# A change to a kernel

A Trainium2 kernel in raw Bass. Each change is traced through the code before it is run; then its result is given, and at the end why.

## The inputs

From the reference program:

~~~python
D_MODEL = 1024
BATCH = 1
SEQ = 128
DEPTH = 1
DEC_BATCH = 1
DEC_SEQ = 2048
PAST_LEN = 128
GRID_W = 64
D_MIX = D_MODEL
D_RNN = D_MIX // 2
D_HY = D_MIX - D_RNN
N_RNN_HEADS = 8
RNN_HEAD_DIM = D_RNN // N_RNN_HEADS
RG_CONV_W = 4
RG_C = 8.0
HY_CONV_W = 3
HY_ORDER = 2
HY_BANDS = 16
HY_EMB = 1 + 2 * HY_BANDS
HY_FH = 64
HY_DECAY_TARGET = 1e-2
HY_DECAY_PCT_SHORT = 0.3
HY_DECAY_PCT_LONG = 1.5
D_FF = ((8 * D_MODEL // 3 + 127) // 128) * 128
FFN_CONV_W = 3
D_IN = 2 * D_RNN + 3 * D_HY
N_MOD = 6
EPS = 1e-6
kernel_name = 'hymba_rglru_hyena_prefix_dit_step'
~~~

The reference program's inputs, by name, type and shape:

~~~text
x_prompt: float32 [1, 128, 1024]
x_sample: float32 [1, 2048, 1024]
state_rglru: float32 [1, 1, 2, 512]
c: float32 [1, 1024]
c_ctx: float32 [1024]
w_ada: float32 [1, 1024, 6144]
b_ada: float32 [1, 6144]
g_norm1: float32 [1, 1024]
g_norm2: float32 [1, 1024]
w_in: float32 [1, 1024, 2560]
rg_conv_w: float32 [1, 4, 512]
rg_conv_b: float32 [1, 512]
rg_gate_w: float32 [1, 2, 2, 8, 64, 64]
rg_gate_b: float32 [1, 2, 2, 512]
rg_a: float32 [1, 2, 512]
hy_conv_w: float32 [1, 3, 1536]
hy_conv_b: float32 [1, 1536]
hf_w1: float32 [1, 33, 64]
hf_b1: float32 [1, 64]
hf_w2: float32 [1, 64, 64]
hf_b2: float32 [1, 64]
hf_w3: float32 [1, 64, 2048]
hf_freq: float32 [1, 2, 64]
hy_bias: float32 [1, 2, 512]
g_rnn_out: float32 [1, 512]
g_hy_out: float32 [1, 512]
w_out: float32 [1, 1024, 1024]
w_up: float32 [1, 1024, 5632]
ffn_conv_w: float32 [1, 3, 3, 2816]
ffn_conv_b: float32 [1, 2816]
w_down: float32 [1, 2816, 1024]
g_final: float32 [1024]
~~~

## The kernel

This version passes the check below. Parts that the changes do not touch are left out, as marked.

~~~python
import math
from contextlib import ExitStack
import numpy as np
import concourse.bass as bass
from concourse import mybir
from concourse.alu_op_type import AluOpType as ALU
F32 = mybir.dt.float32
F32R = mybir.dt.float32r
ACT = mybir.ActivationFunctionType
P = 128
D_MODEL = 1024
KM = D_MODEL // P
SEQ_LAT, SEQ_CTX = 2048, 128
T = SEQ_LAT + SEQ_CTX
# ... lines 15 to 18 left out
D_FF = 2816
KF = D_FF // P
# ... lines 21 to 28 left out
TOKEN_BLOCKS = [(0, 448), (448, 448), (896, 448), (1344, 448), (1792, 384)]
NB = len(TOKEN_BLOCKS)
# ... lines 31 to 33 left out
POS_BLOCKS = [(s, min(512, POS - s)) for s in range(0, POS, 512)]
# ... lines 35 to 67 left out
def norm_semaphores(sem):
    names = ["x_loaded0", "x_loaded1", "x_loaded2", "squared", "folded", "summed", "mean_ready", "inverse_ready", "root_ready",
             "rstd_ready", "scaled_ready", "hi_ready", "lo_ready"]
# ... lines 71 to 91 left out
def norm_wait(engine, nb, name, count):
    engine.wait_ge(nb["sems"][name], nb["start"][name] + count)
# ... lines 94 to 101 left out
def norm_scalar(nc, act, nb, shift, xh):
# ... lines 103 to 113 left out
    def high(b, k):
        s, w = NORM_BLOCKS[b]
        m = LAT if s < CTX_AT else CTX
        n = KM * b + k
        norm_wait(act, nb, "scaled_ready", n + 1)
        scaled = nb["scaled"][:, n % SCALED_SLOTS, :w]
        if shift is None:
            hi = nc.scalar.activation(xh[:, k, s:s + w], scaled, ACT.Copy)
        else:
            hi = nc.scalar.activation(xh[:, k, s:s + w], scaled, ACT.Identity, bias=shift[:, k, m:m + 1])
        norm_inc(hi, nb, "hi_ready")
# ... lines 125 to 129 left out
    for b in range(NNB):
        for k in range(KM):
# ... lines 132 to 134 left out
            high(b, k)
            if b + 1 < NNB and k == 5:
                root(b + 1)
def norm_vector(nc, dve, nb, scale, shift, xh, xl):
# ... lines 139 to 147 left out
    def scaled(b, k):
# ... lines 149 to 153 left out
        if n >= SCALED_SLOTS:
            norm_wait(dve, nb, "lo_ready", n - SCALED_SLOTS + 1)
# ... lines 156 to 158 left out
    def low(b, k):
        s, w = NORM_BLOCKS[b]
        m = LAT if s < CTX_AT else CTX
        n = KM * b + k
        norm_wait(dve, nb, "hi_ready", n + 1)
        value, hi = nb["scaled"][:, n % SCALED_SLOTS, :w], xh[:, k, s:s + w].bitcast(F32)
        if shift is None:
            lo = nc.vector.tensor_tensor(xl[:, k, s:s + w], value, hi, ALU.subtract)
        else:
            lo = nc.vector.scalar_tensor_tensor(out=xl[:, k, s:s + w], in0=value, scalar=shift[:, k, m:m + 1],
                                                in1=hi, op0=ALU.add, op1=ALU.subtract)
        norm_inc(lo, nb, "lo_ready")
    inverse(0)
    lag = SCALED_SLOTS - 2
    for n in range(KM * NNB + lag):
        if n < KM * NNB:
            scaled(n // KM, n % KM)
        if n >= lag:
            low((n - lag) // KM, (n - lag) % KM)
# ... lines 178 to 196 left out
def norm_tensor(pe, nb, ones, ident, first_product):
# ... lines 198 to 222 left out
    for b in range(NNB):
        if b + 1 < NNB:
            spread(b + 1)
        if sum(TOKEN_BLOCKS[done]) <= 256 * b:
# ... lines 227 to 230 left out
    for i in range(done, NB):
        first_product(i)
def wait_for_block(pe, nb, i):
    norm_wait(pe, nb, "lo_ready", KM * -(-sum(TOKEN_BLOCKS[i]) // 256))
def weight_buffers(sb, sem, zero, tag):
    return {
        "zero": zero[:].unsqueeze(2).broadcast_to([P, KM, P]),
        "whole": sb(tag + "_w_whole", [P, KM, P], F32),
        "hi": sb(tag + "_w_hi", [P, 2, KM, P], F32R),
        "lo": sb(tag + "_w_lo", [P, 2, KM, P], F32R),
        "loaded": sem(f"{tag}_w_loaded"),
        "hi_ready": sem(f"{tag}_w_hi_ready"),
# ... lines 243 to 252 stand in the diff
                            ALU.subtract).then_inc(wb["ready"], 1)
def norm_and_weight_splits(nc, pool, nb, wb, units, zeroed=None, zero_ready=None):
    for b in range(NNB):
        norm_gpsimd(nc, pool, nb, b)
        if b in (0, 3):
            weight_split(nc, pool, wb, b // 3, b // 3, first=True)
    if zeroed is not None:
        norm_wait(pool, nb, "summed", NNB)
        nc.gpsimd.memset(zeroed[:], 0.0).then_inc(zero_ready, 1)
    with pool.Fori(1, units // 2) as pair:
        for u in range(2):
            weight_split(nc, pool, wb, pair * 2 + u, u)
def product_block(pe, out, wb, u, xh, xl, s, w):
# ... lines 266 to 270 left out
    last.then_inc(wb["block_done"], 1)
def modulation(nc, sem, d, keep):
# ... lines 273 to 278 left out
    SLOTS = 8
    with ExitStack() as ctx:
# ... lines 281 to 310 left out
        with nc.Block() as block:
# ... lines 312 to 430 left out
            def _(pool):
# ... lines 432 to 437 left out
                for n, (layer, b) in enumerate(flat):
                    pool.wait_ge(counted, n + 1)
                    count = turns[:, n % SLOTS, :POS_BLOCKS[b][1]]
                    nc.gpsimd.tensor_scalar(count, count, -round_magic, None, ALU.add).then_inc(turns_done, 1)
                pool.wait_ge(filled, FILLED["act_c"])
            @block.tensor
            def _(pe):
# ... lines 445 to 455 left out
                for n, (layer, b) in enumerate(flat):
# ... lines 457 to 459 left out
                    if layer == 1:
                        pe.wait_ge(sine_done, flat.index((0, b)) + 1)
# ... lines 462 to 472 left out
def in_proj(nc, sem, d, keep):
    with ExitStack() as ctx:
# ... lines 475 to 499 left out
        wb = weight_buffers(sb, sem, keep["zero"], "in")
# ... lines 501 to 522 left out
        with nc.Block() as block:
            @block.sync
            def _(sp):
# ... lines 526 to 538 left out
                sp.wait_ge(wb["ready"], 1)
# ... lines 540 to 544 left out
                for n in range(N_IN):
# ... lines 546 to 552 left out
                    if n + 2 < N_IN:
                        sp.wait_ge(wb["ready"], n + 2)
# ... lines 555 to 568 left out
            def _(act):
                def evict(n):
                    kind, _ = UNITS[n]
                    if kind == "y":
                        if stores_before(n):
                            act.wait_ge(result_stored, 16 * stores_before(n))
                        for b, (s, w) in enumerate(TOKEN_BLOCKS):
                            act.wait_ge(wb["block_done"], n * NB + b + 1)
                            nc.scalar.activation(result[:, s:s + w], banks[:, b, :w],
                                                 ACT.Gelu_apprx_tanh).then_inc(bank_free, 1)
                        act.wait_ge(bank_free, n * NB + NB)
# ... lines 580 to 585 left out
                    for b, (s, w) in enumerate(TOKEN_BLOCKS):
                        act.wait_ge(wb["block_done"], n * NB + b + 1)
# ... lines 588 to 592 left out
                def gates(ct, direction):
                    job = 2 * ct + direction
                    root = (forward_h, backward_h)[direction]
                    if direction:
                        act.wait_ge(input_ready, job)
                    elif ct:
                        act.wait_ge(mixed_stored, 16 * ct)
                    for gate in range(2):
                        at = gb0 + (2 * direction + gate) * CT + ct
                        for b, (s, w) in enumerate(TOKEN_BLOCKS):
                            n = gate_number(ct, direction, gate, b)
                            act.wait_ge(gate_mm, n + 1)
                            if gate == 0:
                                to = root[:, s:s + w]
                            elif direction == 0:
                                to = gated_x[:, s:s + w]
                            else:
                                to = gate_i[:, b % 2, :w]
                                if ct * NB + b >= 2:
                                    act.wait_ge(x_gated, ct * NB + b - (b >= 2) * 1 if b >= 2 else ct * NB)
                            nc.scalar.activation(to, norm_banks[:, n % 3, :w], ACT.Sigmoid,
                                                 bias=params[:, at:at + 1]).then_inc(gate_done, 1)
                    at = direction * CT + ct
                    act.wait_ge(gate_done, gate_number(ct, direction, 1, 0))
                    if job:
                        act.wait_ge(scanned, 2 * job)
                    nc.scalar.activation(decay, root, ACT.Exp, scale=keep["nsp8"][:, at:at + 1]).then_inc(decay_done, 1)
                    act.wait_ge(decay_done, 2 * job + 1)
                    nc.scalar.activation(root, root, ACT.Tanh, scale=keep["sp4"][:, at:at + 1]).then_inc(decay_done, 1)
                    act.wait_ge(decay_done, 2 * job + 2)
                    nc.scalar.activation(root, root, ACT.Sqrt).then_inc(root_done, 1)
# ... lines 624 to 630 left out
            def _(dve):
                own = Steps(dve, tap_done)
                def convolve(n):
                    kind, tile = UNITS[n]
                    channel, first_tap, y = (tile, 0, x) if kind == "x" else (CT + tile, 1, result)
                    dve.wait_ge(bank_free, n * NB + NB)
# ... lines 637 to 658 left out
                def scan(ct, direction):
# ... lines 660 to 667 left out
                    else:
                        dve.wait_ge(x_gated, NB * (ct + 1))
# ... lines 670 to 715 left out
            def _(pe):
                def first_product(b):
                    s, w = TOKEN_BLOCKS[b]
                    if b == 0:
                        pe.wait_ge(wb["ready"], 1)
                    wait_for_block(pe, nb, b)
                    product_block(pe, banks[:, b, :w], wb, 0, xh, xl, s, w)
                def unit(n):
                    pe.wait_ge(wb["ready"], n + 1)
                    for b, (s, w) in enumerate(TOKEN_BLOCKS):
                        pe.wait_ge(bank_free, (n - 1) * NB + b + 1)
# ... lines 727 to 772 left out
def hyena(nc, sem, d, keep, finished):
    with ExitStack() as ctx:
# ... lines 775 to 785 left out
        gates = sb("hy_gates", [P, T])
# ... lines 787 to 826 left out
        with nc.Block() as block:
            @block.sync
            def _(sp):
# ... lines 830 to 842 left out
                def load_gates(ct, order):
                    sp.dma_start(gates[:], d["pre"][ct + (1 + order) * CT]).then_inc(gates_loaded, 16)
# ... lines 845 to 893 left out
            def _(pe):
                def batch(stage, j, ct, order, turn, f_turn):
# ... lines 896 to 929 left out
                    elif stage == "turn_back":
                        if j == 0:
                            pe.wait_ge(out["first"], turn * 8 + 8)
# ... lines 933 to 1046 left out
            def _(act):
                def batch(stage, j, ct, order, turn, f_turn):
# ... lines 1049 to 1051 left out
                    if stage == "turn_rows":
                        act.wait_ge(mm[stage], turn * 4 + j + 1)
                        nc.scalar.activation(rows[:, 4 * j:4 * j + 4].rearrange("p q c -> p (q c)"), bank,
                                             ACT.Copy).then_inc(out[stage], 1)
# ... lines 1056 to 1062 left out
                    elif stage == "f_first":
                        act.wait_ge(mm[stage], f_turn * 8 + j + 1)
                        nc.scalar.activation(
                            f_by_channel[:, :, 8 * j:8 * j + 8].rearrange("p r (q b) -> p r q b", b=2),
                            filtered.rearrange("p (q r b) -> p r q b", q=4, b=2), ACT.Copy).then_inc(out[stage], 1)
                    elif stage == "second":
# ... lines 1069 to 1074 left out
                        nc.scalar.activation(to[0:64], bank[64:128], ACT.Copy)
                        nc.scalar.activation(to[64:128], bank[0:64], ACT.Copy).then_inc(swap_ready, 1)
                    elif stage == "back1":
                        act.wait_ge(mm[stage], turn * 8 + j + 1)
                        nc.scalar.activation(spectrum_c[:, 8 * j:8 * j + 8, :].rearrange("p r b -> p (r b)"), bank,
                                             ACT.Copy).then_inc(out[stage], 1)
                    elif stage == "f_second":
                        act.wait_ge(mm[stage], f_turn * 8 + j + 1)
                        to = f_re[:, 4 * j:4 * j + 4].rearrange("p q c -> p (q c)")
                        nc.scalar.activation(to[0:64], filtered[0:64], ACT.Copy)
                        last = nc.scalar.activation(to[64:128], filtered[0:64], ACT.Copy).then_inc(re_ready, 1)
                        if j == 0:
                            act.wait_ge(re_ready, f_turn * 9 + 1)
                            nc.scalar.activation(f_re[96:97, 0], filtered[96:97, 0:P], ACT.Copy).then_inc(re_ready, 1)
                    elif stage == "ctx_turn":
                        act.wait_ge(mm[stage], turn + 1)
                        nc.scalar.activation(ctx_rows[:], ctx_bank[:, 0, :P], ACT.Copy).then_inc(out[stage], 1)
                    elif stage == "ctx_filter":
                        act.wait_ge(mm[stage], f_turn + 1)
                        nc.scalar.activation(ctx_f[:, 0], ctx_bank[:, 0, 0:P], ACT.Copy)
                        nc.scalar.activation(ctx_f[:, 1], ctx_bank[:, 0, P:2 * P], ACT.Copy)
                        nc.scalar.activation(ctx_f[:, 2], ctx_bank[:, 0, 0:P], ACT.Copy).then_inc(ctx_copied, 1)
                        act.wait_ge(ctx_copied, f_turn * 2 + 1)
                        nc.scalar.activation(ctx_f[0:1, 2], ctx_f[0:1, 1], ACT.Copy).then_inc(ctx_copied, 1)
                        act.wait_ge(ctx_copied, f_turn * 2 + 2)
                        nc.scalar.activation(ctx_f[0:1, 1], ctx_f[0:1, 1], ACT.Copy, scale=0.0).then_inc(out[stage], 1)
                    elif stage == "ada":
# ... lines 1102 to 1104 left out
                        nc.scalar.activation(ada_rows[:], ada_sums, ACT.Copy).then_inc(out[stage], 1)
                each_turn(act, batch)
            @block.gpsimd
            def _(pool):
# ... lines 1109 to 1113 left out
                def batch(stage, j, ct, order, turn, f_turn):
# ... lines 1115 to 1120 left out
                    elif stage == "back2":
# ... lines 1122 to 1126 left out
                        nc.gpsimd.tensor_tensor(view(z[:, :SEQ_LAT]), gated[:, j % 2].rearrange("p (m b) -> p m b", b=8),
                                                view(gates[:, :SEQ_LAT]), ALU.mult).then_inc(out[stage], 1)
                each_turn(pool, batch)
            @block.vector
            def _(dve):
                def batch(stage, j, ct, order, turn, f_turn):
                    at = CONV_CHAIN.index((stage, j)) if (stage, j) in CONV_CHAIN else 0
                    bank = conv_bank[:, at % 4, :]
                    filtered = filter_bank[:, FILTER_CHAIN.index((stage, j)) % 3] if (stage, j) in FILTER_CHAIN else None
# ... lines 1136 to 1158 left out
                    elif stage == "taps":
                        if turn is None:
# ... lines 1161 to 1208 left out
                    elif stage == "ctx_back":
# ... lines 1210 to 1214 left out
                        nc.vector.tensor_tensor(z[:, CTX_AT:], ctx_tmp[:, 0], gates[:, CTX_AT:],
# ... lines 1216 to 1232 left out
def taps_done(turn):
    return 2 * CT if isinstance(turn, int) and turn == 2 * CT - 1 else turn + 2
def f_order(order, turn):
    return 0 if turn is None else 1 - order
# ... lines 1237 to 1243 stand in the diff
        last = pe.matmul(bank[:, n * P:n * P + P], column(n).broadcast_to([P, P]), ident[:], start=True, stop=True)
    return last
def out_and_up(nc, sem, d, keep, finished):
    pitch = GRID_W + 2
    with ExitStack() as ctx:
# ... lines 1249 to 1251 left out
        xh_first, xl_first = (sb(q + "_first", [P, DIRECT, KM, P], F32R) for q in ("xh2", "xl2"))
# ... lines 1253 to 1256 left out
        xn = sb("normed", [P, 4, KM, P])
        columns_o, columns_x = sb("out_columns", [P, 2, 2]), sb("up_columns", [P, 1])
        banks = ctx.enter_context(nc.psum_tensor("out_up_banks", [P, 8, 512], F32))
        wb = weight_buffers(sb, sem, keep["zero"], "up")
# ... lines 1261 to 1267 left out
        xh_rest, xl_rest = (sb(q + "_rest", [P, TT - DIRECT, KM, P], F32R) for q in ("xh2", "xl2"))
        def in_tile(first, rest, t):
            return first[:, t] if t < DIRECT else rest[:, t - DIRECT]
        def in_block(first, rest, b, k):
            start, count = UP_BLOCKS[b]
            if start < DIRECT:
                return first[:, start:start + count, k]
            return rest[:, start - DIRECT:start - DIRECT + count, k]
# ... lines 1276 to 1278 left out
        factor_bank, gate_bank = banks[:, 0:5], banks[:, 5:7]
# ... lines 1280 to 1285 left out
        r_out, h_out, gated, added = (sem("out_" + q) for q in ("r_scaled", "h_added", "gated", "x_added"))
        x_loaded = [sem(f"residual_loaded{u}") for u in range(3)]
        x_stored = [sem(f"x1_stored{u}") for u in range(3)]
        x_squared, x_mean, x_root, x_rstd, x_scaled, x_turned = (sem("up_x_" + q) for q in (
            "squared", "mean", "root", "rstd", "scaled", "turned"))
        lower_ready, upper_ready = sem("normed_lower_ready"), sem("normed_upper_ready")
        xn_stored = [sem(f"normed_stored{u}") for u in range(2)]
        xn_loaded = [sem(f"normed_loaded{u}") for u in range(4)]
        hi_ready, lo_ready = sem("up_x_hi_ready"), sem("up_x_lo_ready")
        line_filled, grid_filled, tap_done = sem("line_filled"), sem("grid_filled"), sem("up_tap_done")
        gate_out, factor_free, conv_ready, gelu_ready, h_ready, h_stored = (
            sem("up_" + q) for q in ("gate_out", "factor_free", "conv_ready", "gelu_ready", "h_ready", "h_stored"))
        params, mod, ident, ones = (keep[q] for q in ("params", "mod", "ident", "ones"))
        shift, scale = mod[:, SHIFT2:SHIFT2 + KM, :], keep["scale2"]
        go0, fw0, fb0 = PARAMS["go"][0], PARAMS["ffn_w"][0], PARAMS["ffn_b"][0]
# ... lines 1301 to 1308 stand in the diff
        with nc.Block() as block:
            @block.sync
            def _(sp):
                def load_w(k):
# ... lines 1313 to 1321 left out
                def load_x(t):
                    if t >= 3:
                        sp.wait_ge(x_scaled, t - 2)
                        sp.wait_ge(x_stored[t % 3], 16 * (t // 3))
                    sp.dma_start(x[:, t % 3], d["x_rows"][t]).then_inc(x_loaded[t % 3], 16)
                def store_x(t):
# ... lines 1328 to 1334 stand in the diff
                    if t >= DIRECT + 2:
                        sp.wait_ge(xn_stored[t % 2], 16 * ((t - DIRECT) // 2))
# ... lines 1337 to 1349 stand in the diff
                load_o(1)
                for k in range(2, KM):
                    load_w(k)
                    if k < 5:
                        load_x(k - 2)
                for t in range(TT + 1):
                    if t + 2 < TT:
                        load_o(t + 2)
                    if t:
                        store_x(t - 1)
                    if 3 <= t + 2 < TT:
                        load_x(t + 2)
# ... lines 1362 to 1377 stand in the diff
                        sp.wait_ge(wb["ready"], f * 2 + u)
                        sp.dma_start(wb["whole"][:], d["w_up"][f * 2 + u]).then_inc(wb["loaded"], 16)
                    sp.wait_ge(h_ready, f)
                    sp.dma_start(d["hidden_ff"][f - 1], h[:]).then_inc(h_stored, 16)
                sp.wait_ge(h_ready, KF)
                sp.dma_start(d["hidden_ff"][KF - 1], h[:]).then_inc(h_stored, 16)
                sp.wait_ge(h_stored, 16 * (KF + 1))
                for u in range(3):
                    sp.wait_ge(x_stored[u], 16 * len(range(u, TT, 3)))
            @block.scalar
            def _(act):
                def split_w(k):
                    act.wait_ge(out_w_loaded[k % 2], 16 * (k // 2 + 1))
                    nc.scalar.activation(w_hi[:, k], w_whole[:, k % 2], ACT.Copy,
                                         scale=params[:, go0 + k:go0 + k + 1]).then_inc(out_w_hi, 1)
                def split_o(t):
                    if t < TT:
# ... lines 1395 to 1397 left out
                        nc.scalar.activation(oh[:, t % 2], o[:, t % 2], ACT.Copy).then_inc(o_hi, 1)
# ... lines 1399 to 1405 left out
                def scale_r(t, n):
                    if t < TT:
# ... lines 1408 to 1411 left out
                        nc.scalar.activation(flat[:, t % 2, 512 * n:512 * n + 512], acc[:, (4 * t + n) % 5], ACT.Copy,
                                             scale=columns_o[:, t % 2, 0:1]).then_inc(r_out, 1)
                def square_x(t):
                    act.wait_ge(added, t + 1)
                    if t:
                        act.wait_ge(x_scaled, t)
# ... lines 1418 to 1421 left out
                def scale_x(t):
                    act.wait_ge(x_rstd, t + 1)
                    nc.scalar.activation(flat[:, t % 2], x[:, t % 3], ACT.Copy, scale=columns_x[:]).then_inc(x_scaled, 1)
                def lower(t):
                    m, slot = which(t), xn_slot(t)
                    act.wait_ge(x_turned, t + 1)
                    if t >= DIRECT + 4:
                        act.wait_ge(xn_stored[t % 2], 16 * ((t - 4 - DIRECT) // 2 + 1))
                    elif t >= 4:
                        act.wait_ge(lo_ready, t - 3)
                    for k in range(KM // 2):
                        last = nc.scalar.activation(xn[:, slot, k], turned_banks[:, 0, k * P:k * P + P], ACT.Identity,
                                                    bias=shift[:, k, m:m + 1], scale=scale[:, k, m:m + 1])
                    last.then_inc(lower_ready, 1)
                def high(t, again=False):
                    if again:
                        n = t - DIRECT
                        act.wait_ge(xn_loaded[n % 4], 16 * (n // 4 + 1))
                        if t == DIRECT:
                            act.wait_ge(acc_done, 4 * TT)
# ... lines 1442 to 1451 stand in the diff
                            if m == LAT:
                                y = at // GRID_W + 1
                                last = nc.scalar.activation(grid[:, y:y + width // GRID_W, 1:1 + GRID_W],
                                                            source.rearrange("p (y x) -> p y x", x=GRID_W), ACT.Copy)
                            else:
                                last = nc.scalar.activation(line[:, 1:1 + SEQ_CTX], source, ACT.Copy)
                        last.then_inc(gate_out, 1)
                    act.wait_ge(conv_ready, f + 1)
                    nc.scalar.activation(h[:], h[:], ACT.Gelu_apprx_tanh).then_inc(gelu_ready, 1)
# ... lines 1461 to 1467 left out
                for n in range(2):
                    nc.scalar.activation(gate[:, LAT, 512 * n:512 * n + 512], acc[:, 2 * n], ACT.Copy)\
                      .then_inc(gate_copied, 1)
                for t in range(TT + 1):
# ... lines 1472 to 1479 left out
                    if t == TT:
                        for again in range(DIRECT, DIRECT + 3):
                            high(again, True)
                    if t:
                        lower(t - 1)
                        if t - 1 < DIRECT:
# ... lines 1486 to 1497 stand in the diff
                    pool.wait_ge(o_hi, t + 1)
                    if t >= 2:
                        pool.wait_ge(acc_done, 4 * (t - 1))
# ... lines 1501 to 1514 left out
                for t in range(TT):
                    split_o(t)
                    if t == 9:
                        weight_split(nc, pool, wb, 0, 0, first=True)
                    if t == 12:
# ... lines 1520 to 1526 stand in the diff
            def _(pe):
                def statistics(t):
                    if t < TT:
# ... lines 1530 to 1535 left out
                def turn(t):
                    pe.wait_ge(x_scaled, t + 1)
                    if t:
                        pe.wait_ge(lower_ready, t)
                        pe.wait_ge(upper_ready, t)
# ... lines 1541 to 1544 left out
                def accumulate(t, which_half, n):
                    a = 4 * t + 2 * which_half + n
                    if a >= 5:
                        before, i = divmod(a - 5, 4)
                        if i < 2:
                            pe.wait_ge(r_out, 2 * before + i + 1)
                        else:
                            pe.wait_ge(h_out, 2 * before + i - 1)
# ... lines 1553 to 1562 left out
                def product(out, b, u):
                    first, count = UP_BLOCKS[b]
                    out = out[:, :count * P].rearrange("p (t n) -> p t n", n=P)
                    parts = [(wb["hi"], xh_first, xh_rest), (wb["hi"], xl_first, xl_rest), (wb["lo"], xh_first, xh_rest)]
                    for k in range(KM):
                        for j, (weight, value, rest) in enumerate(parts):
                            last = pe.matmul(out, weight[:, u, k], in_block(value, rest, b, k),
                                             start=(k == 0 and j == 0), stop=(k == KM - 1 and j == 2))
                    last.then_inc(wb["block_done"], 1)
                def gates(f, u):
                    for b in range(NB):
                        pe.wait_ge(gate_out, f * NB + max(2, b + 1))
                        product(gate_bank[:, b % 2], b, u)
# ... lines 1576 to 1582 left out
                for t in range(TT):
                    pe.wait_ge(o_hi, t + 1)
                    pe.wait_ge(o_lo, t + 1)
                    accumulate(t, 0, 0)
                    accumulate(t, 0, 1)
                    accumulate(t, 1, 0)
                    statistics(t + 1)
# ... lines 1590 to 1608 stand in the diff
                    pe.wait_ge(wb["ready"], f * 2 + 2)
                    for b in range(NB):
                        pe.wait_ge(factor_free, (f - 1) * NB + (b + 1))
                        product(factor_bank[:, b], b, 1)
            @block.vector
            def _(dve):
# ... lines 1615 to 1635 left out
                def add_h(t, n):
                    at = flat[:, t % 2, 512 * n:512 * n + 512]
                    dve.wait_ge(acc_done, 4 * t + n + 3)
                    dve.wait_ge(r_out, 2 * t + n + 1)
                    nc.vector.scalar_tensor_tensor(out=at, in0=acc[:, (4 * t + 2 + n) % 5],
                                                   scalar=columns_o[:, t % 2, 1:2], in1=at,
                                                   op0=ALU.mult, op1=ALU.add).then_inc(h_out, 1)
                def residual(t):
                    dve.wait_ge(h_out, 2 * t + 2)
# ... lines 1645 to 1648 left out
                def upper(t):
                    m, slot = which(t), xn_slot(t)
                    dve.wait_ge(x_turned, t + 1)
                    if t >= DIRECT + 4:
                        dve.wait_ge(xn_stored[t % 2], 16 * ((t - 4 - DIRECT) // 2 + 1))
                    elif t >= 4:
                        dve.wait_ge(hi_ready, t - 3)
                    for k in range(KM // 2, KM):
                        at = (k - KM // 2) * P
# ... lines 1658 to 1666 stand in the diff
                for n in range(2):
                    nc.vector.tensor_copy(gate[:, CTX, 512 * n:512 * n + 512], acc[:, 2 * n + 1]).then_inc(gate_copied, 1)
                for k in range(KM):
                    split_w(k)
# ... lines 1671 to 1674 left out
                for t in range(TT + 1):
                    if t:
                        rstd_x(t - 1)
                    if t < TT:
                        add_h(t, 0)
                    mean_o(t + 1)
# ... lines 1681 to 1687 stand in the diff
                            low(t - 1)
                    if t < TT:
# ... lines 1690 to 1698 stand in the diff
                    for n, (dy, dx) in enumerate(taps):
                        weight = params[:, bass.ds(f + (fw0 + n * KF), 1)]
                        y = h[:, :SEQ_LAT].rearrange("p (y x) -> p y x", x=GRID_W)
                        window = grid[:, dy:dy + GRID_H, dx:dx + GRID_W]
                        if n == 0:
                            last = nc.vector.tensor_scalar(y, window, weight, params[:, bass.ds(f + fb0, 1)],
                                                           ALU.mult, ALU.add)
                        else:
                            last = nc.vector.scalar_tensor_tensor(out=y, in0=window, scalar=weight, in1=y,
                                                                  op0=ALU.mult, op1=ALU.add)
                        if dy == 1:
                            y, window = h[:, CTX_AT:], line[:, dx:dx + SEQ_CTX]
                            if dx == 0:
                                last = nc.vector.tensor_scalar(y, window, weight, params[:, bass.ds(f + fb0, 1)],
                                                               ALU.mult, ALU.add)
                            else:
                                last = nc.vector.scalar_tensor_tensor(out=y, in0=window, scalar=weight, in1=y,
                                                                      op0=ALU.mult, op1=ALU.add)
                        if n < len(taps) - 1:
                            own.done(last)
                            own.wait()
                        else:
                            last.then_inc(conv_ready, 1)
# ... lines 1722 to 1735 stand in the diff
    with ExitStack() as ctx:
        def sb(name, shape, dt=F32):
            return ctx.enter_context(nc.sbuf_tensor(name, shape, dt))
        WIDE = 3 * P
        wh, wl = sb("down_hi", [P, KF, D_MODEL], F32R), sb("down_lo", [P, KF, D_MODEL], F32R)
# ... lines 1741 to 1746 left out
        banks = ctx.enter_context(nc.psum_tensor("down_banks", [P, 8, 512], F32))
# ... lines 1748 to 1758 left out
        steps = [(g, k) for g in range(len(DOWN_GROUPS)) for k in range(KF)]
        CTX_SPREAD, LAT_SPREAD = 3, 1
        def tokens(g):
            first, count = DOWN_ORDER[DOWN_GROUPS[g][0]], len(DOWN_GROUPS[g])
            if g == 0:
                return [(0, (TT - 1) * P, P), (P, 0, 2 * P)]
            return [(0, first * P, count * P)]
        def width(g):
            return len(DOWN_GROUPS[g]) * P
        def h_count(slot, n):
            return 16 * sum(len(tokens(steps[i][0])) for i in range(slot, n + 1, 3))
        def wait_for_step(engine, n):
            g, k = steps[n]
            if k == KF - 1:
# ... lines 1773 to 1777 left out
        with nc.Block() as block:
            @block.sync
            def _(sp):
# ... lines 1781 to 1797 left out
                for k in range(KF):
                    load_w(k)
                    load_h(k)
                sp.wait_ge(w_ready, KF)
                for i in range(4):
                    load_x(i)
                for n in range(KF, len(steps)):
# ... lines 1805 to 1817 left out
            def _(pe):
                pair = banks.rearrange("p (s n) c -> p s (n c)", n=2)
                spread_columns(pe, pair[:, 3], lambda i: mod[:, GATE2 + i, CTX:CTX + 1], ident, KM).then_inc(spread, 1)
                spread_columns(pe, pair[:, 2], lambda i: params[:, gf0 + i:gf0 + i + 1], ident, KM).then_inc(spread, 1)
                for n, (g, k) in enumerate(steps):
# ... lines 1823 to 1825 left out
                    for at, i in enumerate(DOWN_GROUPS[g]):
# ... lines 1827 to 1836 left out
                        for half in range(2):
                            cols = slice(512 * half, 512 * half + 512)
                            for j, (v, weight) in enumerate(((hh, wh), (hh, wl), (hl, wh))):
                                last = pe.matmul(banks[:, 2 * slot + half], v[:, n % 2, at * P:at * P + P],
                                                 weight[:, k, cols], start=(k == 0 and j == 0),
                                                 stop=(k == KF - 1 and j == 2))
                        if k == KF - 1:
                            last.then_inc(tile_done, 1)
                    if k < KF - 1:
                        last.then_inc(k_done, 1)
                    if g == 0 and k == 0:
                        pe.wait_ge(copied, 4)
                        spread_columns(pe, pair[:, 3], lambda i: mod[:, GATE2 + i, LAT:LAT + 1], ident, KM).then_inc(spread, 1)
            @block.scalar
            def _(act):
                def split_w(k):
                    act.wait_ge(w_loaded[k % 3], 16 * (k // 3 + 1))
                    nc.scalar.activation(wh[:, k], x[:, k % 3], ACT.Copy).then_inc(w_hi, 1)
                def h_high(n):
# ... lines 1856 to 1859 left out
                    nc.scalar.activation(hh[:, n % 2, :width(g)], h[:, n % 3, :width(g)], ACT.Copy).then_inc(h_hi, 1)
# ... lines 1861 to 1869 left out
                for half in range(2):
                    nc.scalar.activation(gain[:, 512 * half:512 * half + 512], banks[:, 4 + half], ACT.Copy).then_inc(copied, 1)
                for k in range(KF):
                    split_w(k)
                    h_high(k)
                for n in range(KF, len(steps)):
# ... lines 1876 to 1885 left out
            def _(dve):
# ... lines 1887 to 1924 left out
                for k in range(KF):
                    split_w(k)
                    h_low(k)
                for n in range(KF, len(steps)):
# ... lines 1929 to 1939 left out
def latent_tables():
    b = np.arange(64)
    first, filter_first = np.zeros((32, 4, 32, 2, 4)), np.zeros((64, 2, 32, 2, 2))
    for k in range(32):
        re = unit_root(b * k, 64).real
        im = unit_root(b * k, 64).imag if k else unit_root(b * 32, 64).real
        for q in range(4):
            first[:, q, k, 0, q], first[:, q, k, 1, q] = re[:32], im[:32]
# ... lines 1948 to 1973 left out
    return (first.reshape(P, 256), filter_first.reshape(P, P), second.reshape(32, P, P).transpose(1, 0, 2),
            back1.reshape(32, P, P).transpose(1, 0, 2), back2.reshape(P, 64))
def context_tables():
# ... lines 1977 to 1980 left out
    forward = np.stack([re, im], 1).reshape(2, P, 2, P)
# ... lines 1982 to 1984 left out
    return forward.transpose(1, 0, 2, 3), np.stack([back_re, back_im], 1)
def filter_tables():
# ... lines 1987 to 1991 left out
    for rt in range(ROW_TILES):
# ... lines 1993 to 2001 left out
        feats[:, rt * P:rt * P + P] = np.concatenate([t[:, None], np.cos(angle), np.sin(angle)], 1).T
        row = np.exp(-t[:, None] * deltas[None, :])
        row[n == length] = 0.0
        decay[:, :, rt, :] = row.reshape(P, CT, P).transpose(1, 0, 2)
# ... lines 2006 to 2034 left out
def columns(a):
    a = np.asarray(a)
    return np.ascontiguousarray(a.reshape(-1, P).T)
def pad_column(a):
    return np.concatenate([np.asarray(a), np.zeros_like(a)], -1)
def units(w, order=None):
    k, n = w.shape
    u = w.reshape(k // P, P, n // P, P).transpose(2, 1, 0, 3)
    return np.ascontiguousarray(u if order is None else u[order])
def layout(x_prompt, x_sample, state_rglru, c, c_ctx, w_ada, b_ada, g_norm1, g_norm2, w_in, rg_conv_w, rg_conv_b,
           rg_gate_w, rg_gate_b, rg_a, hy_conv_w, hy_conv_b, hf_w1, hf_b1, hf_w2, hf_b2, hf_w3, hf_freq, hy_bias,
           g_rnn_out, g_hy_out, w_out, w_up, ffn_conv_w, ffn_conv_b, w_down, g_final):
# ... lines 2047 to 2049 left out
    conv_w = np.concatenate([rg_conv_w[0], np.concatenate([np.zeros((1, 3 * D_HY), f32), hy_conv_w[0]], 0)], 1)
    parts = {
        "g1": columns(g_norm1[0]), "g2": columns(g_norm2[0]), "gf": columns(g_final),
        "go": np.concatenate([columns(g_rnn_out[0]), columns(g_hy_out[0])], 1),
        "cw": np.ascontiguousarray(conv_w.reshape(4, N_CONV, P).transpose(2, 1, 0)).reshape(P, 4 * N_CONV),
        "cb": np.concatenate([columns(rg_conv_b[0]), columns(hy_conv_b[0])], 1),
        "gate_b": columns(rg_gate_b[0]), "rg_a": columns(rg_a[0]), "h0": columns(state_rglru[0, 0]),
        "hy_b": columns(hy_bias[0]), "ffn_w": columns(ffn_conv_w[0]), "ffn_b": columns(ffn_conv_b[0]),
        "mlp_b": columns(np.concatenate([pad_column(hf_b1[0]), pad_column(hf_b2[0])])),
        "mlp_f": columns(pad_column(hf_freq[0])), "ada_b": columns(b_ada[0][ADA_EARLY:]),
    }
    first, filter_first, second, back1, back2 = latent_tables()
    ctx_forward, ctx_back = context_tables()
    feats, decay = filter_tables()
    up = units(w_up[0])
    arrays = {
        "xT": np.concatenate([x_sample[0], x_prompt[0]], 0).T.reshape(KM, P, T),
        "x_rows": np.concatenate([x_sample[0], x_prompt[0]], 0).reshape(TT, P, D_MODEL),
        "cond": np.stack([c[0].reshape(KM, P), c_ctx.reshape(KM, P)], -1).transpose(1, 0, 2),
        "params": np.concatenate([parts[name] for name in PARAMS], 1),
        "ada_bias": np.stack([b_ada[0], b_ada[0]])[:, :ADA_EARLY],
        "w_ada": w_ada[0][:, :ADA_EARLY].reshape(KM, P, -1, 512).transpose(2, 1, 0, 3),
        "w_ada_late": w_ada[0][:, ADA_EARLY:].reshape(KM, P, LATE_TILES, P).transpose(2, 1, 0, 3),
        "w_in": units(w_in[0], order_in),
        "gate_w": rg_gate_w[0].reshape(4, CT, 2, 64, 64).transpose(1, 2, 3, 0, 4),
# ... lines 2075 to 2081 stand in the diff
        "back2_table": back2.astype(f32), "ctx_forward_table": ctx_forward.astype(f32),
        "ctx_back_table": ctx_back.astype(f32),
    }
    return {name: np.ascontiguousarray(a) for name, a in arrays.items()}
SCRATCH = {"pre": [N_IN - CT, P, T], "mixed": [KM, P, T], "x1": [TT, P, D_MODEL], "normed": [TT, P, KM, P], "hidden_ff": [KF, P, T], "hidden": [HY_FH, POS]}
OUTPUTS = {"y": [TT, P, D_MODEL], "states": [P, CT, 2]}
def kernel(**inputs):
# ... lines 2089 to 2098 left out
    y = r.results[0]["y_out"].reshape(T, D_MODEL)
    states = r.results[0]["states_out"].transpose(2, 1, 0).reshape(1, 1, 2, D_RNN)
    return (np.ascontiguousarray(y[SEQ_LAT:])[None], np.ascontiguousarray(y[:SEQ_LAT])[None],
            np.ascontiguousarray(states))
~~~

## The check

Each version is built for the chip and then run in the instruction-level simulator with its race detector on. The run must end, and the outputs must be finite and agree with the reference within bounds. A version can fail by a data race, a semaphore race, a deadlock, NaN or inf, wrong values, a read of memory that it has not written, or a refusal by the build. The simulator fills memory that was never written with NaN and refuses most reads of bytes that still belong to an earlier tile. The race detector takes semaphore waits and drains, with what follows from them, as order. Queue order serves between TensorE's matmuls and transposes, except in the row-tile case below; on another engine it does not order a compute instruction's write after an earlier compute instruction's read, whatever the distance. It also counts as data races, when nothing orders them, two engines on one PSUM bank and 32-partition quadrant, reads included; two matmuls from different row tiles of one tiling mode into one bank and quadrant; and two Pool instructions in which different Q7 cores both read or both write the same 16 partitions, the cores being counted from each operand's start partition. A wait on an engine's compute instruction covers its earlier compute instructions. Most reads of SBUF or PSUM bytes last written under another tensor's name are refused, padding included.

## Change 1, to the kernel above

~~~diff
--- before.py
+++ after.py
@@ -243,10 +243,10 @@
         "ready": sem(f"{tag}_w_ready"),
         "block_done": sem(f"{tag}_block_done"),
     }
-def weight_split(nc, pool, wb, n, u, first=False):
+def weight_split(nc, pool, wb, n, u, first=False, free=None):
     pool.wait_ge(wb["loaded"], n * 16 + 16)
     if not first:
-        pool.wait_ge(wb["block_done"], (n - 1) * NB)
+        pool.wait_ge(wb["block_done"], (n - 1) * NB if free is None else free)
     nc.gpsimd.tensor_tensor(wb["hi"][:, u], wb["whole"][:], wb["zero"], ALU.add).then_inc(wb["hi_ready"], 1)
     pool.wait_ge(wb["hi_ready"], n + 1)
     nc.gpsimd.tensor_tensor(wb["lo"][:, u], wb["whole"][:], wb["hi"][:, u].bitcast(F32),
@@ -1237,7 +1237,10 @@
 def f_ct(order, turn, ct):
     return 0 if turn is None else ct + order
 TT = T // P
-DIRECT = 4
+DIRECT, KEPT = 4, TT - 2
+GATE, FACTOR = 0, 1
+FIRST_BLOCKS = [(FACTOR, 0), (GATE, 0), (FACTOR, 1)] + [(GATE, b) for b in range(1, 5)]\
+    + [(FACTOR, b) for b in range(2, 5)]
 UP_BLOCKS = [(0, 4), (4, 4), (8, 4), (12, 3), (15, 2)]
 def spread_columns(pe, bank, column, ident, tiles):
     for n in range(tiles):
@@ -1301,8 +1304,19 @@
         taps = [(dy, dx) for dy in range(3) for dx in range(3)]
         def which(t):
             return CTX if t == TT - 1 else LAT
-        def xn_slot(t, again=False):
-            return (TT + t - DIRECT if again else t) % 4
+        def xn_slot(t):
+            return t % 4
+        def reloaded(t):
+            n = (t - DIRECT) % 4
+            if n % 2:
+                return x[:, 2 if n == 1 else 0].rearrange("p (k c) -> p k c", c=P)
+            return xn[:, 1 if n == 0 else 2]
+        def normed(t):
+            return reloaded(t) if DIRECT <= t < KEPT else xn[:, xn_slot(t)]
+        def block_count(f, unit, b):
+            if isinstance(f, int):
+                return FIRST_BLOCKS.index((unit, b)) + 1
+            return f * 2 * NB + (unit * NB + b + 1)
         def block_parts(b):
             first, count = UP_BLOCKS[b]
             return segments(first * P, count * P)
@@ -1328,7 +1342,7 @@
                     sp.wait_ge(added, t + 1)
                     sp.dma_start(d["x1"][t], x[:, t % 3]).then_inc(x_stored[t % 3], 16)
                 def store_xn(t):
-                    if t < DIRECT:
+                    if t < DIRECT or t >= KEPT:
                         return
                     sp.wait_ge(lower_ready, t + 1)
                     sp.wait_ge(upper_ready, t + 1)
@@ -1337,13 +1351,17 @@
                     sp.dma_start(d["normed"][t], xn[:, xn_slot(t)]).then_inc(xn_stored[t % 2], 16)
                 def load_xn(t):
                     n = t - DIRECT
-                    if n < 4:
-                        s = TT - 4 + n
-                        sp.wait_ge(xn_stored[s % 2], 16 * ((s - DIRECT) // 2 + 1))
-                    else:
+                    if n >= 4:
                         sp.wait_ge(hi_ready, t - 3)
                         sp.wait_ge(lo_ready, t - 3)
-                    sp.dma_start(xn[:, xn_slot(t, True)], d["normed"][t]).then_inc(xn_loaded[n % 4], 16)
+                    elif n % 2:
+                        s = 14 + n // 2
+                        sp.wait_ge(x_scaled, s + 1)
+                        sp.wait_ge(x_stored[s % 3], 16 * (s // 3 + 1))
+                    else:
+                        s = 13 + n // 2
+                        sp.wait_ge(xn_stored[s % 2], 16 * ((s - DIRECT) // 2 + 1))
+                    sp.dma_start(reloaded(t), d["normed"][t]).then_inc(xn_loaded[n % 4], 16)
                 load_w(0)
                 load_o(0)
                 load_w(1)
@@ -1362,16 +1380,14 @@
                     if t >= 2:
                         store_xn(t - 2)
                     if t == TT - 1:
-                        load_xn(DIRECT)
+                        for again in range(DIRECT, DIRECT + 4):
+                            load_xn(again)
                     if t == 8:
                         sp.dma_start(wb["whole"][:], d["w_up"][0]).then_inc(wb["loaded"], 16)
                     if t == 11:
                         sp.wait_ge(wb["ready"], 1)
                         sp.dma_start(wb["whole"][:], d["w_up"][1]).then_inc(wb["loaded"], 16)
-                load_xn(DIRECT + 1)
-                load_xn(DIRECT + 2)
-                store_xn(TT - 1)
-                for t in range(DIRECT + 3, TT):
+                for t in range(DIRECT + 4, KEPT):
                     load_xn(t)
                 with sp.Fori(1, KF) as f:
                     for u in range(2):
@@ -1442,10 +1458,10 @@
                     else:
                         act.wait_ge(lower_ready, t + 1)
                         act.wait_ge(upper_ready, t + 1)
-                    nc.scalar.activation(in_tile(xh_first, xh_rest, t), xn[:, xn_slot(t, again)], ACT.Copy).then_inc(hi_ready, 1)
-                def tile(f, gate_unit):
+                    nc.scalar.activation(in_tile(xh_first, xh_rest, t), normed(t), ACT.Copy).then_inc(hi_ready, 1)
+                def tile(f):
                     for b in range(NB):
-                        act.wait_ge(wb["block_done"], f * 2 * NB + (gate_unit * NB + b + 1))
+                        act.wait_ge(wb["block_done"], block_count(f, GATE, b))
                         start = UP_BLOCKS[b][0] * P
                         for at, width, m in block_parts(b):
                             source = gate_bank[:, b % 2, at - start:at - start + width]
@@ -1486,12 +1502,12 @@
                             high(t - 1)
                 act.sem_inc(gate_out, 2)
                 for t in range(DIRECT + 3, TT):
-                    high(t, True)
+                    high(t, t < KEPT)
                 act.wait_ge(line_filled, 1)
                 act.wait_ge(grid_filled, 1)
-                tile(0, 1)
+                tile(0)
                 with act.Fori(1, KF) as f:
-                    tile(f, 0)
+                    tile(f)
             @block.gpsimd
             def _(pool):
                 def split_o(t):
@@ -1520,7 +1536,9 @@
                         weight_split(nc, pool, wb, 1, 1, first=True)
                 pool.wait_ge(gated, TT)
                 nc.gpsimd.memset(grid[:], 0.0).then_inc(grid_filled, 1)
-                with pool.Fori(1, KF) as pair:
+                for u in range(2):
+                    weight_split(nc, pool, wb, 2 + u, u, free=max(block_count(0, u, b) for b in range(NB)))
+                with pool.Fori(2, KF) as pair:
                     for u in range(2):
                         weight_split(nc, pool, wb, pair * 2 + u, u)
             @block.tensor
@@ -1590,19 +1608,20 @@
                     if t:
                         turn(t - 1)
                     accumulate(t, 1, 1)
-                pe.wait_ge(wb["ready"], 1)
-                for b in range(NB):
-                    first, count = UP_BLOCKS[b]
-                    pe.wait_ge(lo_ready, first + count)
-                    pe.wait_ge(r_out, 2 * TT)
-                    pe.wait_ge(h_out, 2 * TT - (b in (0, 1)) * 1)
-                    product(factor_bank[:, b], b, 0)
-                    if b == 0:
+                pe.wait_ge(wb["ready"], 2)
+                for unit, b in FIRST_BLOCKS:
+                    pe.wait_ge(lo_ready, sum(UP_BLOCKS[b]))
+                    if unit == FACTOR:
+                        pe.wait_ge(r_out, 2 * TT)
+                        pe.wait_ge(h_out, 2 * TT - (b in (0, 1)) * 1)
+                        product(factor_bank[:, b], b, 1)
+                    else:
+                        pe.wait_ge(lower_ready, TT)
+                        pe.wait_ge(upper_ready, TT)
+                        pe.wait_ge(gate_out, max(2, b + 1))
+                        product(gate_bank[:, b % 2], b, 0)
+                    if (unit, b) == FIRST_BLOCKS[0]:
                         turn(TT - 1)
-                pe.wait_ge(lower_ready, TT)
-                pe.wait_ge(upper_ready, TT)
-                pe.wait_ge(wb["ready"], 2)
-                gates(0, 1)
                 with pe.Fori(1, KF) as f:
                     pe.wait_ge(wb["ready"], f * 2 + 1)
                     gates(f, 0)
@@ -1658,9 +1677,9 @@
                         last = nc.vector.tensor_scalar(xn[:, slot, k], turned_banks[:, 1, at:at + P],
                                                        scale[:, k, m:m + 1], shift[:, k, m:m + 1], ALU.mult, ALU.add)
                     last.then_inc(upper_ready, 1)
-                def low(t, again=False):
+                def low(t):
                     dve.wait_ge(hi_ready, t + 1)
-                    nc.vector.tensor_tensor(in_tile(xl_first, xl_rest, t), xn[:, xn_slot(t, again)],
+                    nc.vector.tensor_tensor(in_tile(xl_first, xl_rest, t), normed(t),
                                             in_tile(xh_first, xh_rest, t).bitcast(F32),
                                             ALU.subtract).then_inc(lo_ready, 1)
                 dve.wait_ge(gate_spread, 4)
@@ -1681,7 +1700,7 @@
                     rstd_o(t + 1)
                     if t == TT:
                         for again in range(DIRECT, DIRECT + 3):
-                            low(again, True)
+                            low(again)
                     if t:
                         upper(t - 1)
                         if t - 1 < DIRECT:
@@ -1690,9 +1709,9 @@
                         add_h(t, 1)
                         residual(t)
                 for t in range(DIRECT + 3, TT):
-                    low(t, True)
+                    low(t)
                 dve.sem_inc(h_stored, 16)
-                def tile(f, factor_unit):
+                def tile(f):
                     own = Steps(dve, tap_done, f * (len(taps) - 1))
                     dve.wait_ge(gate_out, f * NB + (2 + NB))
                     dve.wait_ge(h_stored, f * 16 + 16)
@@ -1722,14 +1741,14 @@
                     dve.wait_ge(gelu_ready, f + 1)
                     for b, (first, count) in enumerate(UP_BLOCKS):
                         s, w = first * P, count * P
-                        dve.wait_ge(wb["block_done"], f * 2 * NB + (factor_unit * NB + b + 1))
+                        dve.wait_ge(wb["block_done"], block_count(f, FACTOR, b))
                         nc.vector.tensor_tensor(h[:, s:s + w], h[:, s:s + w], factor_bank[:, b, :w],
                                                 ALU.mult).then_inc(factor_free, 1)
                     dve.wait_ge(factor_free, f * NB + NB)
                     dve.sem_inc(h_ready, 1)
-                tile(0, 0)
+                tile(0)
                 with dve.Fori(1, KF) as f:
-                    tile(f, 1)
+                    tile(f)
 DOWN_ORDER = [TT - 1] + list(range(TT - 1))
 DOWN_GROUPS = [range(s, min(s + 3, TT)) for s in range(0, TT, 3)]
 def ffn_down(nc, sem, d, keep):
@@ -2075,7 +2094,7 @@
         "mlp_w1": hf_w1[0], "mlp_w2": hf_w2[0],
         "mlp_w3": hf_w3[0].reshape(64, 2, 2, CT, P).transpose(3, 2, 0, 1, 4).reshape(CT, P, 2, P),
         "w_out": w_out[0].reshape(KM, P, D_MODEL),
-        "w_up": np.concatenate([up[:1], up[KF:KF + 1], np.stack([up[KF + 1:], up[1:KF]], 1).reshape(-1, P, KM, P)]),
+        "w_up": np.stack([up[KF:], up[:KF]], 1).reshape(-1, P, KM, P),
         "w_down": w_down[0].reshape(KF, P, D_MODEL),
         "ident": np.eye(P, dtype=f32), "feats": feats, "decay": decay,
         "first_table": first.astype(f32), "filter_first_table": filter_first.astype(f32), "second_table": second.astype(f32), "back1_table": back1.astype(f32),
~~~

### Trace

1. Hunks in order.
- `weight_split` gains `free`, replacing the `block_done` threshold.
- `KEPT = TT - 2` = 15; `GATE, FACTOR = 0, 1`; `FIRST_BLOCKS` lists ten (unit, block) pairs.
- `xn_slot` loses `again`; `reloaded`, `normed` and `block_count` are new. Reloads go to `xn` slots 1, 2 and `x` slots 2, 0.
- `store_xn` skips tiles 15 and 16; `load_xn` has new waits and destinations.
- SP loads tiles 4 to 7 in iteration 16, then 8 to 14.
- ACT: `high` reads `normed(t)`; `tile` uses `block_count`; tiles 15 and 16 are read without reload.
- Pool: splits 2 and 3 peeled out of the loop, `Fori(2, KF)`.
- PE: ten first products in `FIRST_BLOCKS` order, factor on weight slot 1, gate on slot 0.
- DVE: `low` and `tile` follow.
- Host: `w_up` order becomes gate, factor for every f.

2. Weight order. The old array was up[0], up[KF], up[KF+1], up[1], and so on. The old first factor product used slot 0 (up[0]) and `gates(0, 1)` used up[KF]. The new stack gives n=0: up[KF], n=1: up[0], n=2: up[KF+1], n=3: up[1]. The PE now calls `product(factor_bank[:, b], b, 1)` and `product(gate_bank[:, b % 2], b, 0)`, so up[0] feeds the factor and up[KF] the gate. The loop already used u=0 for gates and u=1 for the factor. The values agree, and `pe.wait_ge(wb["ready"], 2)` covers both splits.

3. Counts. The order is F0 G0 F1 G1 G2 G3 G4 F2 F3 F4. For f=0, gate blocks have `block_done` 2, 4, 5, 6, 7 and factor blocks 1, 3, 8, 9, 10. For a loop register f, `f * 2 * NB + (unit * NB + b + 1)` gives 11..15 for gate and 16..20 for factor at f=1, and 221−10=211..215 and 216..220 at f=21, matching the PE loop. `tile(0)` passes an int and `tile(f)` a loop value, so the right branch is taken.

4. Pool reuse of weight slots. Would the old threshold for n=2 be too small? It was (2−1)*5 = 5, while the gate products end at 7. The peeled call passes max = 7 for u=0 and 10 for u=1. The PE completes matmuls in program order, so 7 means G4 has read `hi[:, 0]`. n=4 waits 15, the end of the f=1 gate blocks; n=5 waits 20. SP's load for n=2 waits `ready` 2 and n=3 waits `ready` 3, so `whole` is free each time. Closed.

5. Stores and the first reloads. Stores cover t=4..14. Odd ones are 5, 7, 9, 11, 13, total 80; even ones 4..14, total 96. `load_xn(4)`: s=13, waits `xn_stored[1]` at 16*(9//2+1)=80 and writes `xn[:, 1]`, the slot of 13. `load_xn(6)`: s=14, waits `xn_stored[0]` at 96 and writes `xn[:, 2]`, the slot of 14. Both slots have no later `lower` or `upper`: tile 15 takes slot 3 and tile 16 slot 0.

6. DRAM order. Does `load_xn(4)` read `normed[4]` before its even-parity store landed, since it waits only on the odd semaphore? On SP, `store_xn(14)` ran before, with `xn_stored[t % 2], 16 * ((t - DIRECT) // 2)` = 80, covering even stores 4 to 12. `load_xn(5)` reads `normed[5]` without an `xn_stored` wait of its own, but SP already waited for the odd 80. Tile 14's reload follows the 96 wait. The Trainium skill on DMA says the full completion count is the ordering, and each semaphore's previous store was waited for before the next was issued. Closed by those waits.

7. Reloads into `x`. `load_xn(5)`: s=14, slot 2, waits `x_scaled` 15 and `x_stored[2]` 16*5=80 (tiles 2, 5, 8, 11, 14). `load_xn(7)`: s=15, slot 0, waits `x_scaled` 16 and `x_stored[0]` 96 (0, 3, 6, 9, 12, 15). `load_x(16)` uses slot 1. SP waited `added` in `store_x`, so the DVE write is ordered, and `x_scaled` covers earlier ACT reads including the square. No later tile uses slots 0 or 2. The view `"p (k c) -> p k c"` splits a 1024 row into 8 by 128, the shape of `normed[t]`, and is an ordinary free-dimension view.

8. Could `x` share bytes with `xh_rest`, `grid` or `h`? The allocation lines are left out. The last `x` stores were waited for only by SP at the end of the block, while ACT, DVE and Pool wrote those later buffers without any wait on `x_stored`. Sharing `grid` with `x` would have raced with the store of `x` in the version that passes, so there the ordering itself excludes it; for `xh_rest` and `h` it is likely, not shown, that no bytes are shared.

9. Later reloads. n≥4 waits `hi_ready` and `lo_ready` at t−3. t=8 writes `xn[:, 1]` after 5, meaning tile 4 was read by ACT and DVE. t=9 writes `x[:, 2]` after 6. t=11 writes `x[:, 0]` after 8. t=14 writes `xn[:, 2]` after 11. `high` runs in tile order 0..16, so counts name tiles correctly. `xn_loaded[n % 4]` waits 16*(n//4+1) match, one load in flight per semaphore.

10. Kept tiles. `lower(15)` writes slot 3 after `xn_stored[1]` 64 (5, 7, 9, 11); `lower(16)` writes slot 0 after `xn_stored[0]` 80 (through 12). `high(15)` and `high(16)` take the branch waiting `lower_ready` and `upper_ready` at t+1. `low` waits `hi_ready`, which carries the load or both halves. `normed(t)` selects the same source on both engines. `normed[15]` and `[16]` in DRAM are never read.

11. Deadlock at the turn of phases. SP in iteration 16 blocks until `x_scaled` 16. That needs tile 15's residual, whose `x` and `o` loads were issued at SP iteration 13; tile 16's loads were issued at 14. ACT and DVE at t=17 need tiles 4, 5, 6 loaded, all independent of the turn of tile 16. Then `lower(16)` needs `turn(TT - 1)`, which the PE issues after F0. F0 needs `lo_ready` 4, `r_out` 34 and `h_out` 33, all reached at t=16. The exact order in the omitted ACT lines 1472 to 1479 is unseen, but those lines are unchanged.

12. First products and gate banks. G0 waits `lower_ready` and `upper_ready` 17 and `gate_out` 2, given by ACT after its loop. F1 and G1 wait `lo_ready` 8; G2 waits `lo_ready` 12 and `gate_out` 3, G3 4, G4 `lo_ready` 17 and 5. ACT reaches `tile(0)` after `high(16)`, a path that waits on no first product but F0 (through `turn(TT - 1)`), and evicts G0 at `block_done` 2, G1 at 4. G2 reuses bank 0 of `gate_bank` only after G0's eviction, G3 after G1's. F2..F4 follow without needing DVE. At f=1, gate b=0 waits `gate_out` 7, G4's eviction.

13. Factor banks. The final accumulations 65, 66, 67 lie in banks 0, 1, 2. F0 is safe by `r_out` 34; F1 by `h_out` 33, which covers 66; F2 waits 34. DVE reads the factor banks at 1, 3, 8, 9, 10, after the respective products, and `factor_free` reaches 5 before f=1 needs more.

14. Weaker transitive order. Old `high(7)` followed reloads tied to tile 16. ACT still issues it after `lower(16)` and DVE issues `low(7)` after `upper(16)`, both behind `x_turned` 17. ACT now writes `grid` from `block_done` 2 on instead of 6, but `xh` and `xl` stay live throughout every f, so they cannot share its bytes.

15. Weighing. No fault was found. The riskiest new access is the DMA of `normed[7]` into `x[:, 0]`, closed by `sp.wait_ge(x_stored[s % 3], 16 * (s // 3 + 1))` together with the `x_scaled` wait. Remaining doubt lies in unseen allocations and name reuse. The forecast is that the version passes.

Verdict before the run: it passes the check (chance of passing: 87 in 100).

### Result

The version passed the check.

## Why change 1 passed

A near version failed with a data race:

~~~text
RaceCondition: Single-core race (core 0)
READ(up_w_hi) without proper synchronization with prior op WRITE(up_w_hi) which is Pool instruction #294, but this READ is only synchronized with Pool instructions through #293.
Prior Instruction I-10401 :  PL TensorTensor wait:S[up_block_done]>=R[Pool_tmp_10398] out=[dt.float32r@up_w_hi_set:[[2048, 128], [1, 1024]]] in=[dt.float32@up_w_whole_set:[[1024, 128], [1, 1024]], dt.float32@zero_set:[[1, 128], [0, 8], [0, 128]]] op=AluOpType.add  update:S[up_w_hi_ready]++1
[cut]
~~~

From that version to this one (the hunks that bear on the fault; 2 others are left out):

~~~diff
--- before.py
+++ after.py
@@ -244,8 +244,8 @@
         "block_done": sem(f"{tag}_block_done"),
     }
-def weight_split(nc, pool, wb, n, u, first=False):
+def weight_split(nc, pool, wb, n, u, first=False, free=None):
     pool.wait_ge(wb["loaded"], n * 16 + 16)
     if not first:
-        pool.wait_ge(wb["block_done"], (n - 1) * NB)
+        pool.wait_ge(wb["block_done"], (n - 1) * NB if free is None else free)
     nc.gpsimd.tensor_tensor(wb["hi"][:, u], wb["whole"][:], wb["zero"], ALU.add).then_inc(wb["hi_ready"], 1)
     pool.wait_ge(wb["hi_ready"], n + 1)
@@ -1537,5 +1537,7 @@
                 pool.wait_ge(gated, TT)
                 nc.gpsimd.memset(grid[:], 0.0).then_inc(grid_filled, 1)
-                with pool.Fori(1, KF) as pair:
+                for u in range(2):
+                    weight_split(nc, pool, wb, 2 + u, u, free=max(block_count(0, u, b) for b in range(NB)))
+                with pool.Fori(2, KF) as pair:
                     for u in range(2):
                         weight_split(nc, pool, wb, pair * 2 + u, u)
@@ -1613,11 +1615,10 @@
                         pe.wait_ge(r_out, 2 * TT)
                         pe.wait_ge(h_out, 2 * TT - (b in (0, 1)) * 1)
-                        product(factor_bank[:, b], b, 0)
+                        product(factor_bank[:, b], b, 1)
                     else:
                         pe.wait_ge(lower_ready, TT)
                         pe.wait_ge(upper_ready, TT)
-                        pe.wait_ge(wb["ready"], 2)
                         pe.wait_ge(gate_out, max(2, b + 1))
-                        product(gate_bank[:, b % 2], b, 1)
+                        product(gate_bank[:, b % 2], b, 0)
                     if (unit, b) == FIRST_BLOCKS[0]:
                         turn(TT - 1)
~~~

The easiest place to break is Pool's reuse of `wb["hi"]` and `wb["lo"]`. `FIRST_BLOCKS` interleaves the units, so factor blocks finish at `block_done` 1, 3, 8, 9, 10 and gate blocks at 2, 4, 5, 6, 7. Split n=2 rewrites slot 0. The passing version puts the gate there and waits for `free=max(block_count(0, u, b) for b in range(NB))`, which is 7. Split n=3 rewrites slot 1 and waits for 10.

The near version put the factor on slot 0 and waited for `(n - 1) * NB` = 5, with F2, F3 and F4 still to read it. Its message shows a Pool add writing `up_w_hi` behind `S[up_block_done]>=R[...]`, and a read synchronised with Pool only through #293. The message gives neither the reader's engine nor the slot; likely it is one of those three factor products on PE against the n=2 split, first trip of `Fori(1, KF)`. A threshold of 5 would also be too small for the gate on slot 0, since G3 and G4 end at 6 and 7 (not run).

The rule, from the code: a count on a shared semaphore frees a slot only when it covers that slot's last reader. The message confirms the unordered pair. In the kernel before the change all five factor blocks came first, so 5 was exact.

The trace in hindsight. The forecast was right. Step 4 decided it: it recounted 7 and 10 as the last readers of slots 0 and 1, against an old threshold of 5, and step 2 fixed which unit sits in which slot. Step 8 rests on left-out allocations and argues from the earlier pass; step 14 reasons about sharing in the same unseen lines. Step 11 leaves unseen ACT lines open. For the simulator the pass settles those doubts about shared bytes and deadlock; it settles nothing about the chip.

To carry over. When products that share one completion semaphore are reordered or interleaved, recount for each weight slot the position of its last reader, and compare it with the threshold that the rewriting engine waits for.
